# A change to a kernel

A Trainium2 kernel in raw Bass. Each change is traced through the code before it is run; then its result is given, and at the end why.

## The inputs

From the reference program:

~~~python
D_MODEL = 1024
BATCH = 1
SEQ = 512
DEPTH = 1
DEC_BATCH = 8
DEC_SEQ = 4
PAST_LEN = 2048
PAGE_SIZE = 128
ATTN_HEADS = 8
ATTN_KV_HEADS = 2
GROUP = ATTN_HEADS // ATTN_KV_HEADS
HEAD_DIM = 64
ATTN_WIDTH = ATTN_HEADS * HEAD_DIM
KV_WIDTH = ATTN_KV_HEADS * HEAD_DIM
WINDOW = 128
ROPE_THETA = 10000.0
GLA_HEADS = 4
GLA_KEY_WIDTH = D_MODEL // 2
GLA_VALUE_WIDTH = D_MODEL
GLA_DK = GLA_KEY_WIDTH // GLA_HEADS
GLA_DV = GLA_VALUE_WIDTH // GLA_HEADS
GLA_GATE_RANK = 16
GLA_GATE_NORMALIZER = 16.0
GLA_CHUNK = 16
N_GROUPS = 4
EXPERTS_PER_GROUP = 8
N_EXPERTS = N_GROUPS * EXPERTS_PER_GROUP
TOP_K_IN_GROUP = 2
EXPERT_FF = 256
EPS = 1e-6
IN_PROJ_WIDTH = ATTN_WIDTH + 2 * KV_WIDTH + 2 * GLA_KEY_WIDTH + 2 * GLA_VALUE_WIDTH + GLA_GATE_RANK + 2 * D_MODEL
kernel_name = 'hybrid_swa_gla_hmoe_step'
_drawn_inputs = setup_inputs
def setup_inputs(seed: int = 0) -> dict:
    key = jax.random.key(seed)
    ks = jax.random.split(key, 24)
    f32 = jnp.float32
    L = DEPTH
    def nrm(k, shape, scale):
        return jax.random.normal(k, shape, f32) * scale
    return {
        'x_prompt': nrm(ks[0], (BATCH, SEQ, D_MODEL), 1.0),
        'x_sample': nrm(ks[1], (DEC_BATCH, DEC_SEQ, D_MODEL), 1.0),
        'cache_win_k': nrm(ks[2], (L, DEC_BATCH, WINDOW, ATTN_KV_HEADS, HEAD_DIM), 1.0),
        'cache_win_v': nrm(ks[3], (L, DEC_BATCH, WINDOW, ATTN_KV_HEADS, HEAD_DIM), 1.0),
        'state_gla': nrm(ks[4], (L, DEC_BATCH, GLA_HEADS, GLA_DK, GLA_DV), 0.5),
        'norm_mix': 1.0 + nrm(ks[5], (L, D_MODEL), 0.02),
        'w_in': nrm(ks[6], (L, D_MODEL, IN_PROJ_WIDTH), D_MODEL ** -0.5),
        'w_gla_f2': nrm(ks[7], (L, GLA_GATE_RANK, GLA_KEY_WIDTH), GLA_GATE_RANK ** -0.5),
        'b_gla_f': nrm(ks[8], (L, GLA_KEY_WIDTH), 0.1),
        'gla_norm': 1.0 + nrm(ks[9], (L, GLA_DV), 0.02),
        'attn_sinks': nrm(ks[10], (L, ATTN_HEADS), 0.5),
        'w_proj_attn': nrm(ks[11], (L, ATTN_WIDTH, D_MODEL), ATTN_WIDTH ** -0.5),
        'w_proj_gla': nrm(ks[12], (L, GLA_VALUE_WIDTH, D_MODEL), GLA_VALUE_WIDTH ** -0.5),
        'w_out': nrm(ks[13], (L, D_MODEL, D_MODEL), D_MODEL ** -0.5),
        'norm_ffn': 1.0 + nrm(ks[14], (L, D_MODEL), 0.02),
        'w_router_group': nrm(ks[15], (L, D_MODEL, N_GROUPS), D_MODEL ** -0.5),
        'b_router_group': nrm(ks[16], (L, N_GROUPS), 0.01),
        'w_router_expert': nrm(ks[17], (L, D_MODEL, N_EXPERTS), D_MODEL ** -0.5),
        'b_router_expert': nrm(ks[18], (L, N_EXPERTS), 0.01),
        'w_exp_gate': nrm(ks[19], (L, N_EXPERTS, D_MODEL, EXPERT_FF), D_MODEL ** -0.5),
        'w_exp_up': nrm(ks[20], (L, N_EXPERTS, D_MODEL, EXPERT_FF), D_MODEL ** -0.5),
        'w_exp_down': nrm(ks[21], (L, N_EXPERTS, EXPERT_FF, D_MODEL), EXPERT_FF ** -0.5),
        'norm_final': 1.0 + nrm(ks[22], (D_MODEL,), 0.02),
    }
def setup_inputs(seed=0):
    import zlib
    import numpy as np
    out = dict(_drawn_inputs(seed))
    spreads = {}
    factors = {'gla_norm': 3.848,
     'attn_sinks': 8.0,
     'b_router_group': 14.817,
     'b_router_expert': 3.118,
     'norm_final': 7.961}
    for name, (base, spread) in spreads.items():
        noise = np.random.default_rng([zlib.crc32(name.encode()), seed]).standard_normal(out[name].shape)
        drawn = base * np.exp(spread * noise) if base else spread * noise
        out[name] = __import__('jax').numpy.asarray(drawn.astype(out[name].dtype))
    for name, factor in factors.items():
        out[name] = (out[name] * factor).astype(out[name].dtype)
    return out
~~~

## The kernel

This version passes the check below. Parts that the changes do not touch are left out, as marked.

~~~python
import concourse.bass as bass
from concourse import mybir
from contextlib import ExitStack
import numpy as np
D, NTOK, NPROMPT, NB = 1024, 544, 512, 5
KC = D // 128
AH, KVH, HD, M4 = 8, 2, 64, 4
GH, DK, DV = 4, 128, 256
DB, DS, WIN = 8, 4, 128
NE, NG, EPG, FF = 32, 4, 8, 256
EPS = 1e-6
HALF = NTOK // 2
# ... lines 13 to 60 left out
    at, where, cols = 0, {}, []
# ... lines 62 to 77 left out
def decoder_step(nc, a, o):
    F, R, I, BF = mybir.dt.float32, mybir.dt.float32r, mybir.dt.int32, mybir.dt.bfloat16
# ... lines 80 to 82 left out
    BASE = 16640
    H0 = BASE
    D0 = H0 + 40960
# ... lines 86 to 88 left out
    def at(name, shape, dt, offset):
        return nc.alloc_sbuf_tensor_at(name, shape, dt, offset=offset)
    def small(name, shape, dt=F):
        n = int(np.prod(shape[1:])) * (2 if dt == BF else 4)
        off = used[0]
# ... lines 94 to 100 left out
    SG = at("merge_gates", [128, KC, 2, NTOK], F, D0 + 52224)
    MTMP = at("merge_tmp", [128, 2, NTOK], F, H0 + 34816)
    MT = [at("mergedT_hi", [128, KC, NTOK], R, H0), at("mergedT_lo", [128, KC, NTOK], R, H0 + 17408)]
# ... lines 104 to 113 left out
    QT = at("attn_qT", [128, M4, NTOK], F, D0 + 58880)
# ... lines 115 to 127 left out
    ST = at("gla_state", [128, GH, DV], F, H0 + 34816)
# ... lines 129 to 137 left out
    AMT = at("gla_attnT", [128, GH, 128], F, D0 + 87296)
    S2 = [at(f"s_state_{g}", [128, 2, DB, DV], F, D0 + 17408 * (g + 1)) for g in range(2)]
    SMQ = at("s_q_masked", [128, GH, DB, 32], F, D0 + 82688)
# ... lines 141 to 147 stand in the diff
    W1 = W0 + 32768
    WGU = [at(f"expert_gate_up_{b}", [128, 2, 2, KC, FF], F, off) for b, off in enumerate((D0, D0 + 49152, H0))]
    WDN = [at(f"expert_down_{b}", [128, 2, 2, D], F, off) for b, off in enumerate((D0 + 32768, W1))]
    XG = [at(f"gathered_{u}", [128, D], F, H0 + 32768 + 4096 * u) for u in range(2)]
    H2 = at("h2_rows", [128, NB, D], F, W0)
    XT = [at(f"gatheredT_{u}", [128, KC, 128], F, W0 + 20480 + 4096 * u) for u in range(2)]
# ... lines 154 to 167 left out
    V0 = W0 + 13312
# ... lines 169 to 176 left out
    def cst(name):
        s, n = where[name]
        return CF[:, s:s + n]
# ... lines 180 to 185 left out
    V4 = at("s_gla_v", [128, 2, 128], F, E0 + 1536)
    GNC = small("gla_norm_columns", [128, 2])
    HT4 = small("s_hT", [128, KC, 32])
    MT4 = at("s_mergedT", [128, KC, 32], F, used[0] - 1024)
# ... lines 190 to 218 left out
    def late(name, shape, dt=F):
        off = late_used[0]
# ... lines 221 to 269 left out
    OUT_UNIT = 31
# ... lines 271 to 280 left out
        kind, j = KIND[u][0], KIND[u][1]
# ... lines 282 to 308 left out
    side = {}
    def slots(us):
        return [(u, i) for u in us for i in range(len(order(u)))]
    side[(2, 1)] = [("T", 4), ("CT", 0)]
    side[(2, 2)] = [("T", 0)]
    side[(2, 3)] = [("T", 1), ("CT", 1)]
    side[(2, 4)] = [("T", 2), ("F", 0), ("T", 3)]
# ... lines 316 to 331 stand in the diff
    side[dslots[14]].append(("SP", 0))
    side[dslots[20]] = [("SA", 0), ("OR", 0)]
    for g in range(2):
        side[dslots[21 + g]] = [("SO", g)]
        for q in range(2):
            side[dslots[23 + 2 * g + q]] = [("SU", g, q)]
    side[dslots[27]] = [("SS", 0)]
    for g in range(2):
        after = R_UNIT + 2 * g + 1
# ... lines 341 to 348 left out
    with ExitStack() as ctx:
        BANKS = ctx.enter_context(nc.psum_tensor("bank", [128, 8, 512], F))
        P = [BANKS[:, i, :] for i in range(8)]
# ... lines 352 to 361 left out
        main_mm = sem("main_mm")
# ... lines 363 to 368 left out
        sq_mm, sq_out, s_exp, s_norm, s_exp_in = (sem(n) for n in ("sq_mm", "sq_out", "s_exp", "s_norm", "s_exp_in"))
        sp_turned, sp_out, sv_mm, at_hi, at_lo = (sem(n) for n in ("sp_turned", "sp_out", "sv_mm", "at_hi", "at_lo"))
        sc_out = sem("sc_out")
# ... lines 372 to 375 left out
        (ga_mm, ga_out, gk_turned, gk_out, gat_turned, gat_out, gd_mm, go_out, gu_out) = (
            sem(n) for n in ("ga_mm", "ga_out", "gk_turned", "gk_out", "gat_turned", "gat_out", "gd_mm", "go_out", "gu_out"))
# ... lines 378 to 380 left out
        so_mm, so_out, skm_ready, su_mm, su_out = (sem(n) for n in ("so_mm", "so_out", "skm_ready", "su_mm", "su_out"))
# ... lines 382 to 386 left out
        sg_out, m_read, m_sum, mt_hi, mt_lo = (sem(n) for n in ("sg_out", "m_read", "m_sum", "mt_hi", "mt_lo"))
# ... lines 388 to 397 left out
        gathered = [sem("gathered0"), sem("gathered1")]
# ... lines 399 to 428 left out
        def _(sp):
            def load_x(bl):
                sp.dma_start(XS[0:rows(bl), bl, :], xrows(bl)).then_inc(x_in[bl], 16)
            load_x(4)
            load_x(0)
            sp.dma_start(NMIX[:], a["norm_mix"].partition_broadcast(128).rearrange("p a n -> p (a n)")).then_inc(norm_in, 16)
            sp.dma_start(CF[:, 0:128], a["tables"][:, 0:128]).then_inc(ident_in, 16)
            for bl in (1, 2, 3):
                load_x(bl)
            def load_unit(u):
                for dst, src in unit_loads(u):
                    sp.dma_start(dst, src).then_inc(raw_in[slot(u)], 16)
            def next_unit(u):
                if u >= 2:
                    sp.wait_ge(lo_done, u - 1)
                    if by_rows(u - 2):
                        sp.wait_ge(main_mm, STEP[(u - 2, 4)])
                load_unit(u)
            for u in range(NU - 2):
                next_unit(u)
                if u == 1:
                    sp.dma_start(CF[:, 128:NCONST], a["tables"][:, 128:NCONST]).then_inc(tables_in, 16)
            sp.wait_ge(main_mm, unit_done(OUT_UNIT - 1))
            sp.wait_ge(mt_lo, 16)
            for bl in range(NB):
                sp.dma_start(X2[0:rows(bl), bl, :], xrows(bl)).then_inc(x2_in, 16)
            for u in (NU - 2, NU - 1):
                next_unit(u)
            def load_gate_up(b, experts):
                for half, e in enumerate(experts):
                    for m, name in enumerate(("w_exp_gate", "w_exp_up")):
                        sp.dma_start(WGU[b][:, half, m, :, :].rearrange("p k n -> p (k n)"),
                                     expert_rows(name, e).rearrange("(p k) n -> p (k n)", k=KC)).then_inc(gate_up_in[b], 16)
            def load_down(b, experts):
                for half, e in enumerate(experts):
                    sp.dma_start(WDN[b][:, half, :, :], expert_rows("w_exp_down", e).rearrange("(j p) n -> p j n", p=128)).then_inc(down_in[b], 16)
# ... lines 465 to 468 left out
            sp.dma_start(NFFN[:], a["norm_ffn"].partition_broadcast(128).rearrange("p a n -> p (a n)")).then_inc(norm_in, 16)
            load_gate_up(0, pair(0))
            load_down(0, pair(0))
            load_gate_up(1, pair(1))
            sp.wait_ge(main_mm, unit_done(NU - 1))
# ... lines 474 to 479 stand in the diff
                    sp.wait_ge(gu_done, n - 1)
                    load_gate_up((n + 1) % 3, pair(n + 1))
                sp.wait_ge(dn_done, n - 1)
                load_down(n % 2, pair(n))
            sp.wait_ge(iters_ready, 2)
            turns = sp.value_load(ITI[0:1, 0:1], min_val=NFIX // 2, max_val=(NFIX + OVH) // 2)
            with sp.Fori(PEELED, turns) as i:
                for u in range(2):
                    experts = [sp.value_load(ETI[0:1, :, :].rearrange("o p h -> o (p h)")[:, bass.ds(4 * i + 2 * u + half, 1)],
                                             min_val=0, max_val=NE - 1) for half in range(2)]
                    sp.wait_ge(gu_done, 2 * i + u - 1)
                    load_gate_up((2 * PEELED + u) % 3, experts)
                    sp.wait_ge(dn_done, 2 * i + u - 1)
                    load_down(u, experts)
            sp.wait_ge(scattered[0], 16 * turns + 16)
            sp.wait_ge(scattered[1], 16 * turns + 16)
            for bl in range(NB):
                for k in range(2):
                    sp.dma_start(YI[2 * bl + k][0:rows(bl), :],
                                 tok_d[k * NTOK + bl * 128:k * NTOK + bl * 128 + rows(bl), :]).then_inc(x_in[bl], 16)
            for bl in range(NB):
                sp.wait_ge(out_rows, bl + 1)
                dst = o["y_prompt"][0, bl * 128:(bl + 1) * 128, :] if bl < 4 else o["y_sample"].rearrange("b t d -> (b t) d")
                sp.dma_start(dst, YI[2 * bl + 1][0:rows(bl), :]).then_inc(out_stored, 16)
            sp.wait_ge(out_stored, 16 * NB)
        @block.gpsimd
        def _(pool):
# ... lines 507 to 521 left out
            for m in range(M4):
                with nc.allow_non_contiguous_dma(reason="sinks of the sampled tokens' rows"):
                    pool.dma_start(SINKS[4 * m:4 * m + 4, :],
                                   a["attn_sinks"][0].rearrange("(g m) -> m g", m=M4)[m:m + 1, :].to_broadcast([4, 2])).then_inc(params_in, 16)
# ... lines 526 to 541 left out
            for g in range(2):
                for e in range(2):
                    pool.dma_start(S2[g][:, e], a["state_gla"][0, :, 2 * g + e].rearrange("b k v -> k b v")).then_inc(state_in[g], 16)
            pool.wait_ge(gu_out, 8)
            pool.dma_start(o["prompt_gla_state"][0, 0].rearrange("h k v -> k h v"), ST[:]).then_inc(pstate_stored, 16)
            for g in range(2):
                pool.wait_ge(su_out, 2 * g + 2)
                for e in range(2):
                    pool.dma_start(o["sample_gla_state"][0, :, 2 * g + e].rearrange("b k v -> k b v"), S2[g][:, e]).then_inc(state_stored[g], 16)
# ... lines 551 to 567 left out
            def gather(u, col):
                pool.indirect_dma_start(out=XG[u][:], out_offset=None, in_=h2_d,
                                        in_offset=bass.IndirectOffsetOnAxis(ap=col[:], axis=0),
                                        bounds_check=NTOK - 1, oob_is_err=False).then_inc(gathered[u], 16)
# ... lines 572 to 612 left out
        def _(pe):
            mm = nc.tensor.matmul
# ... lines 615 to 656 left out
            def main(u, s):
# ... lines 658 to 685 left out
                elif kind == "r" and first:
                    if j == 0 and s == 4:
                        pe.wait_ge(su_out, 4)
                    elif j == 0:
                        pe.wait_ge(sg_out, 4 * 6 + s + 1)
                    else:
                        pe.wait_ge(g_rows, POS[s] + 1)
                elif kind == "gate":
                    if j == 0:
                        pe.wait_ge(vg_out, NB + POS[s] + 1)
                    elif j < 7:
                        pe.wait_ge(sg_out, 4 * (j - 1) + s + 1)
                    else:
                        pe.wait_ge(g_rows, NB + POS[s] + 1)
                elif kind == "proj":
# ... lines 701 to 704 left out
                    elif j == 1:
                        pe.wait_ge(sg_out, 4 * KC)
                    else:
# ... lines 708 to 714 stand in the diff
                    ks0, ks = 4 * half, range(8 if kind == "kv" else 4)
                    if s == 4:
                        ins = sample_step((MT4 if kind == "out" else HT4)[:], sample_chunks(u), ks0, ks, first, last)
# ... lines 718 to 721 left out
                elif kind == "gate":
                    br = s // 2
                    ins = column_tile(u, (2 * br, 2 * br + 1), 256, 128 * br, 0, HTv, range(8), (s % 2,))
                else:
                    b0 = 4 if j % 2 == 0 else 0
# ... lines 727 to 743 left out
            def side_pe(step):
# ... lines 745 to 781 left out
                elif kind == "SQ":
# ... lines 783 to 785 left out
                    else:
                        pe.wait_ge(sq_out, n)
                    for bi in range(2):
                        b = 2 * n + bi
                        for g in range(2):
                            q = SQT[64 * g:64 * g + 64, b, :]
                            mm(P[5 + g][0:16, 160 * bi:160 * bi + 128], q, CKT[64 * g:64 * g + 64, b, :], start=True, stop=True)
                            ins = mm(P[5 + g][0:16, 160 * bi + 128:160 * bi + 160], q, KT[64 * g:64 * g + 64, NPROMPT:NTOK],
                                     start=True, stop=True)
# ... lines 795 to 800 stand in the diff
                    ins.then_inc(sp_turned, 1)
                elif kind == "SV":
                    pe.wait_ge(sp_out, 2)
# ... lines 804 to 812 left out
                elif kind == "SW":
                    pe.wait_ge(sp_out, 3)
                    for bh in range(2):
                        ins = nc.tensor.transpose(P[7][:, 256 + 128 * bh:384 + 128 * bh], SVR[:, bh, :], ident)
                    ins.then_inc(sv_mm, 1)
# ... lines 818 to 824 stand in the diff
                        pe.wait_ge(pt_out, n - 1)
                    k0, kn = (128 * (bl - 1), 256) if bl else (0, 128)
                    for m in range(2):
                        for g in range(2):
                            ins = mm(P[5 + g][:, 256 * m + 256 - kn:256 * m + 256],
                                     QT[64 * g:64 * g + 64, 2 * mh + m, 128 * bl:128 * bl + 128], KT[64 * g:64 * g + 64, k0:k0 + kn],
                                     start=True, stop=True)
# ... lines 832 to 837 stand in the diff
                        for m in range(M4):
                            ins = nc.tensor.transpose(P[5 + kt][:, 128 * m:128 * m + 128], SC[:, n % 2, m, 128 * kt:128 * kt + 128], ident)
                    ins.then_inc(qs_turned, 1)
                elif kind == "QV":
# ... lines 842 to 849 left out
                elif kind == "G":
                    st = step[2]
                    if st == 0:
# ... lines 853 to 869 left out
                        ins.then_inc(gk_turned, 1)
# ... lines 871 to 910 left out
                elif kind == "SO":
# ... lines 912 to 914 left out
                    for c in range(4):
                        mm(P[(7, 4)[n]][32 * c:32 * c + 32, 0:128], AMT4[32 * c:32 * c + 32, n, :], V4[32 * c:32 * c + 32, n, :],
                           start=True, stop=False, tile_position=(32 * c, 32 * c))
                    for b in range(DB):
                        for c in range(4):
                            ins = mm(P[(7, 4)[n]][32 * c:32 * c + 32, 0:128], SMQ[:, 2 * n + c // 2, b, :],
                                     S2[n][:, c // 2, b, 128 * (c % 2):128 * (c % 2) + 128],
                                     start=False, stop=(b == DB - 1), tile_position=(0, 32 * c))
                    ins.then_inc(so_mm, 1)
                elif kind == "SU":
                    g, q = n, step[2]
                    pe.wait_ge(skm_ready, g + 1)
                    pe.wait_ge(so_out, 2)
                    if 2 * g + q:
# ... lines 929 to 935 stand in the diff
                    pe.wait_ge(su_out, 4)
                    mm(P[7][:, 0:2], cst("same_head"), OSQ[:, 4, 0:2], start=True, stop=True).then_inc(ss_mm, 1)
                elif kind == "GT":
                    g, bl = n, step[2]
# ... lines 940 to 1018 left out
            pe.wait_ge(gathered[0], 16)
            turn_rows(0)
            def expert_pair(i, u):
# ... lines 1022 to 1037 left out
                pe.wait_ge(gathered[v], 16 * i + (16 if u == 0 else 32))
# ... lines 1039 to 1065 left out
        def _(act):
# ... lines 1067 to 1069 left out
            def square_x(bl):
# ... lines 1071 to 1076 left out
                A(RST[0:n, bl:bl + 1], SSQ[0:n, bl:bl + 1], ACT.Sqrt, bias=EPSC[0:n, :], scale=1.0 / D).then_inc(root, 1)
            def split_hi(u):
# ... lines 1079 to 1083 left out
                A(WS[:, slot(u), 0, 0:n], RAW[:, slot(u), 0:n], ACT.Copy).then_inc(hi_done, 1)
            def ht_hi(bl):
                n = rows(bl)
                for q in range(2):
                    act.wait_ge(h_turned, 2 * POS[bl] + q + 1)
                    turned = h_bank(bl, q)[:].rearrange("p (k n) -> p k n", k=4)[:, :, 0:n]
                    if bl == 4:
                        A(HT4[:, 4 * q:4 * q + 4, :], turned, ACT.Copy).then_inc(h4_out, 1)
                    A(HT[:, 0, 4 * q:4 * q + 4, 128 * bl:128 * bl + n], turned, ACT.Copy).then_inc(h_hi, 1)
# ... lines 1093 to 1102 left out
            def main(u, s):
# ... lines 1104 to 1107 left out
                if kind == "kv":
                    act.wait_ge(k_roped, POS[s] + 1)
                    if s == 4:
                        A(VT[0:32, 4, :], P[4][32:64, 0:128], ACT.Copy).then_inc(v_copied, 1)
                    else:
                        A(VT[:, s, :], P[s][:, 128:256], ACT.Copy).then_inc(v_copied, 1)
                elif kind == "qkg":
                    c = 2 * j + s
                    for hf in range(2):
                        A(QKG[:, c, HALF * hf:HALF * hf + HALF], P[2 * (c % 2) + hf][:, 0:HALF], ACT.Copy,
                          scale=float(DK) ** -0.5 if c < 4 else 1.0).then_inc(qg_out, 1)
                elif kind == "v":
                    if s == 4:
                        act.wait_ge(decay_ready, 1)
                        A(V4[:, j, :], P[4][:, 0:128], ACT.Copy).then_inc(vg_out, 1)
                    else:
                        if (j, s) == (0, 0):
                            act.wait_ge(sp_turned, 1)
                            act.wait_ge(sv_mm, 2)
                        A(VG[:, s, 512 * j:512 * j + 512], P[s][:], ACT.Copy).then_inc(vg_out, 1)
                elif kind == "r":
# ... lines 1129 to 1139 stand in the diff
                        if j == 0:
                            A(DUMMY[:], EPSC[:], ACT.Sqrt)
                    for bl in ((), (0,), (1,), (2, 4), (3,))[POS[s]]:
# ... lines 1143 to 1146 left out
            def square_half(j, bl):
# ... lines 1148 to 1152 left out
                if j:
                    act.wait_ge(half_sums, 1)
                    act.wait_ge(squares, 2 * NB + i + 1)
                    A(RST[0:n, bl:bl + 1], SSH[0:n, 1, bl:bl + 1], ACT.Sqrt, bias=SSB[0:n, bl:bl + 1], scale=1.0 / D).then_inc(root, 1)
            def side_act(step):
                kind, n = step[0], step[1]
                if kind == "T":
                    r = rows(n)
                    act.wait_ge(qk_turned, POS[n] + 1)
                    A(QT[:, :, 128 * n:128 * n + r], P[5][:, 0:M4 * r].rearrange("p (m t) -> p m t", m=4), ACT.Copy,
                      scale=float(HD) ** -0.5).then_inc(qk_out, 1)
                    A(KT[:, 128 * n:128 * n + r], P[6][:, 0:r], ACT.Copy).then_inc(qk_out, 1)
                    if n == 4:
                        act.wait_ge(qk_out, 2)
                        A(SQT[:].rearrange("p b (m t) -> p b m t", m=4), QT[:, :, NPROMPT:NTOK].rearrange("p m (b t) -> p b m t", t=DS),
                          ACT.Copy).then_inc(qk_out, 1)
                elif kind == "CT":
                    act.wait_ge(ck_turned, n + 1)
                    A(CKT[:, 4 * n:4 * n + 4, :], P[7][:].rearrange("p (b t) -> p b t", b=4), ACT.Copy).then_inc(ck_out, 1)
                elif kind == "F":
                    act.wait_ge(f_mm, 1)
                    act.wait_ge(k_roped, NB)
                    for hf in range(2):
                        A(FLT[:, HALF * hf:HALF * hf + HALF], P[(7, 4)[hf]][:, 0:HALF], ACT.Copy).then_inc(low_out, 1)
                elif kind == "ZA":
# ... lines 1178 to 1180 left out
                    A(ZT[:], ZT[:], ACT.Exp, scale=-1.0).then_inc(z_abs, 1)
# ... lines 1182 to 1188 left out
                elif kind == "ST":
                    act.wait_ge(sp_turned, 1)
                    A(PTO[:], P[5][:, 0:256], ACT.Copy).then_inc(sp_out, 1)
                    A(PTN[:], P[6][0:32, 0:256], ACT.Copy).then_inc(sp_out, 1)
                elif kind == "SV":
                    act.wait_ge(sv_mm, 1)
                    A(SVR[:], P[7][:, 0:256].rearrange("p (b n) -> p b n", b=2), ACT.Copy).then_inc(sp_out, 1)
# ... lines 1196 to 1201 left out
                elif kind == "QS":
                    act.wait_ge(qs_max, n + 1)
                    w = n % 2
                    k0 = 0 if n >= 2 else 128
# ... lines 1206 to 1215 left out
                elif kind == "QV":
                    bl, mh = n // 2, n % 2
                    act.wait_ge(qv_mm, n + 1)
                    A(AT[:, 0, 2 * mh:2 * mh + 2, 128 * bl:128 * bl + 128],
                      P[7][:, 0:256].rearrange("p (m t) -> p m t", m=2), ACT.Copy).then_inc(at_hi, 1)
                elif kind == "GP" or (kind == "G" and step[2] == 1 and n < 3):
# ... lines 1222 to 1224 left out
                    A(QD[:], QD[:], ACT.Exp, scale=1.0 / 16).then_inc(k_exp, 1)
                    if kind == "GP":
                        exp_b(0)
                if kind == "G":
                    st = step[2]
                    if st == 0:
                        act.wait_ge(gk_turned, n + 1)
                        A(KHR[:], P[6][:].rearrange("p (h t) -> p h t", h=GH), ACT.Copy).then_inc(gk_out, 1)
                    elif st == 1:
                        act.wait_ge(gat_turned, n + 1)
                        A(AMT[:], P[5][:].rearrange("p (h t) -> p h t", h=GH), ACT.Copy).then_inc(gat_out, 1)
# ... lines 1236 to 1336 left out
            for bl in range(NB):
# ... lines 1338 to 1341 left out
                A(RST[:, bl:bl + 1], SSQ[:, bl:bl + 1], ACT.Sqrt, bias=EPSC[:], scale=1.0 / D).then_inc(root, 1)
        @block.vector
        def _(dve):
# ... lines 1345 to 1355 left out
            def split_lo(u):
                dve.wait_ge(hi_done, u + 1)
                n = unit_size(u)
                V.tensor_tensor(WS[:, slot(u), 1, 0:n], RAW[:, slot(u), 0:n], WS[:, slot(u), 0, 0:n].bitcast(F), ALU.subtract).then_inc(lo_done, 1)
# ... lines 1360 to 1365 left out
            def ht_lo(bl):
                n = rows(bl)
                for q in range(2):
                    dve.wait_ge(h_hi, 2 * POS[bl] + q + 1)
                    part = HT[:, :, 4 * q:4 * q + 4, 128 * bl:128 * bl + n]
                    V.tensor_tensor(part[:, 1], h_bank(bl, q)[:].rearrange("p (k n) -> p k n", k=4)[:, :, 0:n],
                                    part[:, 0].bitcast(F), ALU.subtract).then_inc(h_lo, 1)
# ... lines 1373 to 1399 left out
            def main(u, s):
# ... lines 1401 to 1429 left out
                elif kind == "proj":
                    dve.wait_ge(main_mm, STEP[(u, s)])
                    dve.wait_ge(sg_out, 4 * KC)
                    if j:
                        dve.wait_ge(mt_hi, j)
                        dve.wait_ge(mt_lo, 2 * j)
# ... lines 1436 to 1449 stand in the diff
                            dve.wait_ge(x2_in, 16 * NB)
                        else:
                            dve.wait_ge(squares, 2 * NB)
# ... lines 1453 to 1475 left out
            def side_dve(step):
# ... lines 1477 to 1492 left out
                elif kind == "SQ":
# ... lines 1494 to 1501 left out
                    ins.then_inc(sq_out, 1)
                    if n == 3:
                        dve.wait_ge(sq_out, 4)
# ... lines 1505 to 1509 left out
                        V.tensor_tensor(SS[:], SS[:], SMX[:].unsqueeze(2).to_broadcast([16, 16, 160]), ALU.subtract).then_inc(s_exp_in, 1)
                elif kind == "SN":
# ... lines 1512 to 1515 left out
                    V.tensor_tensor(SS[:], SS[:], SSM[:].unsqueeze(2).to_broadcast([16, 16, 160]), ALU.mult).then_inc(s_norm, 1)
# ... lines 1517 to 1522 left out
                elif kind == "QS":
                    w, mh = n % 2, n % 2
                    k0 = 0 if n >= 2 else 128
                    dve.wait_ge(qs_mm, n + 1)
                    if n == 0:
                        dve.wait_ge(kv_stored, 16 * (2 + 2 * DB))
                    if n >= 2:
                        dve.wait_ge(qs_turned, n - 1)
                    for q in range(2):
                        ins = V.tensor_tensor(SC[:, w, 2 * q:2 * q + 2, k0:256],
                                              P[5 + q][:].rearrange("p (m k) -> p m k", m=2)[:, :, k0:256],
                                              cst("window")[:, k0:256].unsqueeze(1).to_broadcast([128, 2, 256 - k0]), ALU.add)
                    ins.then_inc(sc_out, 1)
                    dve.wait_ge(sc_out, n + 1)
                    link(V.tensor_reduce(MX[:, w, :], SC[:, w, :, k0:256], axis=AX.X, op=ALU.max))
                    sk = SINK[:].rearrange("p (g m) -> p g m", g=2)[:, :, 2 * mh:2 * mh + 2]
                    mx, esk = (t[:, w, :].rearrange("p (g m) -> p g m", g=2) for t in (MX, ESK))
# ... lines 1540 to 1545 stand in the diff
                    V.tensor_tensor(SC[:, w, :, k0:256], SC[:, w, :, k0:256],
                                    DEN[:, w, :].unsqueeze(2).to_broadcast([128, 4, 256 - k0]), ALU.mult).then_inc(qs_norm, 1)
                elif kind == "QV":
                    bl, mh = n // 2, n % 2
                    dve.wait_ge(at_hi, n + 2)
                    V.tensor_tensor(AT[:, 1, 2 * mh:2 * mh + 2, 128 * bl:128 * bl + 128],
                                    P[7][:, 0:256].rearrange("p (m t) -> p m t", m=2),
                                    AT[:, 0, 2 * mh:2 * mh + 2, 128 * bl:128 * bl + 128].bitcast(F), ALU.subtract).then_inc(at_lo, 1)
# ... lines 1554 to 1562 left out
                elif kind == "G":
                    st = step[2]
                    if st == 0:
# ... lines 1566 to 1568 left out
                        for i in range(4):
                            w = 32 * (i + 1)
                            pr = slice(32 * i, 32 * i + 32)
                            ins = V.tensor_tensor(AM[pr, :, 0:w], P[5][pr, :].rearrange("p (h s) -> p h s", h=GH)[:, :, 0:w],
                                                  cst("causal")[pr, 0:w].unsqueeze(1).to_broadcast([32, GH, w]), ALU.mult)
                        ins.then_inc(ga_out, 1)
                    elif st == 1:
                        if n < 3:
# ... lines 1577 to 1582 stand in the diff
                            h = 2 * (st - 2) + hh
                            src = bank[:, 256 * hh:256 * hh + 256]
                            if n == 0:
                                ins = V.tensor_copy(ST[:, h, :], src)
                            else:
                                ins = V.scalar_tensor_tensor(out=ST[:, h, :], in0=ST[:, h, :], scalar=EBL[:, h:h + 1], in1=src,
# ... lines 1589 to 1595 stand in the diff
                    V.tensor_tensor(SKH[:].rearrange("p h (b t) -> p h b t", t=DS), b4[:, :, :, DS - 1:DS].to_broadcast([128, GH, DB, DS]),
                                    b4, ALU.subtract).then_inc(s_arg, 1)
                    dve.wait_ge(s_exps, 1)
                    q4, k4 = QKG[:, 0:4, NPROMPT:NTOK], QKG[:, 4:8, NPROMPT:NTOK]
# ... lines 1600 to 1602 left out
                elif kind == "SA":
# ... lines 1604 to 1609 left out
                    V.tensor_tensor(AMT4[:], P[5][:, 0:64].rearrange("p (g t) -> p g t", g=2),
                                    cst("s_causalT").unsqueeze(1).to_broadcast([128, 2, 32]), ALU.mult).then_inc(sa_out, 1)
# ... lines 1612 to 1629 left out
                elif kind == "OR":
                    dve.wait_ge(params_in, 16 * NPARAMS)
                    V.tensor_tensor(WR[:], WR[:], NFC[:].unsqueeze(2).to_broadcast([128, KC, 36]), ALU.mult).then_inc(router_scaled, 1)
                    V.tensor_scalar(BEFORE[:], cst("causal"), -1.0, 1.0, ALU.mult, ALU.add)
                    V.memset(ONES[:], 1.0)
                    V.tensor_copy(HALFROW[:].rearrange("p (b e) -> p b e", b=NB), cst("half_row")[0:1, :].unsqueeze(1).to_broadcast([1, NB, NE]))
                    dve.wait_ge(o_squares, 16)
                    o_rstd(slice(0, 4), slice(0, 4), OSQ[:, 0:4], NB + 1)
# ... lines 1638 to 1643 stand in the diff
                    for e in range(2):
                        for b in range(4):
                            st = S2[g][:, e, 4 * q + b, :].rearrange("p (x v) -> p x v", x=2)
                            ins = V.scalar_tensor_tensor(out=st, in0=st, scalar=SEBL[:, 2 * g + e, 4 * q + b:4 * q + b + 1],
# ... lines 1648 to 1655 stand in the diff
                elif kind == "GT":
                    g, bl = n, step[2]
                    t = NB * g + POS[bl]
                    dve.wait_ge(gt_hi, t + 1)
                    for e in range(2):
                        out, turned = turned_half(GT[:, 1], t, g, bl, e)
                        upper = turned_half(GT[:, 0], t, g, bl, e)[0]
                        ins = V.scalar_tensor_tensor(out=out, in0=turned, scalar=GNC[:, e:e + 1], in1=upper.bitcast(F),
                                                     op0=ALU.mult, op1=ALU.subtract)
                    ins.then_inc(gt_lo, 1)
            def masked_k(g):
# ... lines 1667 to 1675 stand in the diff
                dve.wait_ge(root, n_root)
                link(V.reciprocal(ORS[:, bs, hs], ORS[:, bs, hs]))
            def k_ref(c, i):
                return LA[:, :, 128 * c + 32 * i + 15]
            def decays_arg(c):
# ... lines 1681 to 1688 left out
                V.tensor_tensor(QD[:].rearrange("p h (i t) -> p h i t", i=4), bq,
                                bq[:, :, :, 15:16].to_broadcast([128, GH, 4, 32]), ALU.subtract).then_inc(k_arg, 1)
            def decays_use(c):
                dve.wait_ge(k_exp, c + 1)
                for i in range(4):
                    w = 32 * (i + 1)
                    kv = [t[:, KOFF[i] * GH:(KOFF[i] + w) * GH].rearrange("p (h w) -> p h w", h=GH) for t in (KTL, KD)]
# ... lines 1696 to 1701 stand in the diff
                dve.wait_ge(b_exp, c + 1)
                V.tensor_tensor(KH[:], KH[:], QKG[:, 4:8, 128 * c:128 * c + 128], ALU.mult)
                V.tensor_tensor(QB[:], QB[:], QKG[:, 0:4, 128 * c:128 * c + 128], ALU.mult).then_inc(b_ready, 1)
            def run_units(us):
                for u in us:
                    for i, s in enumerate(order(u)):
# ... lines 1708 to 1730 left out
            V.tensor_tensor(RG[2][:], lg, per_token(R1["gmax"], NG), ALU.subtract).then_inc(l_exp_in, 1)
# ... lines 1732 to 1737 left out
            V.tensor_tensor(R1["d"][:], R1["v2"][:], R1["v1"][:], ALU.subtract).then_inc(l_exp_in, 1)
# ... lines 1739 to 1760 left out
            V.tensor_tensor(RANK[:], ranks, per_expert(cst("half_row")), ALU.subtract).then_inc(rank_read, 1)
# ... lines 1762 to 1894 left out
    given.update(tables=tables, rope=rope)
# ... lines 1896 to 1900 left out
~~~

## The check

Each version is built for the chip and then run in the instruction-level simulator with its race detector on. The run must end, and the outputs must be finite and agree with the reference within bounds. A version can fail by a data race, a semaphore race, a deadlock, NaN or inf, wrong values, a read of memory that it has not written, or a refusal by the build. The simulator fills memory that was never written with NaN and refuses most reads of bytes that still belong to an earlier tile. The race detector takes semaphore waits and drains, with what follows from them, as order. Queue order serves between TensorE's matmuls and transposes, except in the row-tile case below; on another engine it does not order a compute instruction's write after an earlier compute instruction's read, whatever the distance. It also counts as data races, when nothing orders them, two engines on one PSUM bank and 32-partition quadrant, reads included; two matmuls from different row tiles of one tiling mode into one bank and quadrant; and two Pool instructions in which different Q7 cores both read or both write the same 16 partitions, the cores being counted from each operand's start partition. A wait on an engine's compute instruction covers its earlier compute instructions. Most reads of SBUF or PSUM bytes last written under another tensor's name are refused, padding included.

## Change 1, to the kernel above

~~~diff
--- before.py
+++ after.py
@@ -141,7 +141,7 @@
     KHR4 = at("s_k_to_end_rows", [128, 2, 128], F, D0 + 86784)
     O4 = at("s_gla_out", [128, 2, 128], F, D0 + 87808)
     AMT4 = at("s_attnT", [128, 2, 32], F, D0 + 88832)
-    SKM = at("s_k_masked", [128, DB, 128], F, H0 + 34816)
+    SKM = [at(f"s_k_masked_{g}", [128, DB, 128], F, off) for g, off in enumerate((H0 + 34816, D0 + 73984))]
     RAW = at("w_raw", [128, 2, 2048], F, W0)
     WS = at("w_split", [128, 2, 2, 2048], R, W0 + 16384)
     X2 = at("x_after_mix", [128, NB, D], F, D0 + 81920)
@@ -316,16 +316,14 @@
     bslots, cslots, dslots = slots(range(3, V_UNIT)), slots(range(V_UNIT, 11)), slots(range(11, R_UNIT))
     for r in range(4):
         side[bslots[r]] = [("SQ", r), ("Z", r)]
-    side[bslots[4]] = [("SN", 0), ("ZA", 0)]
-    side[bslots[5]] = [("ZL", 0)]
-    side[bslots[6]] = [("ST", 0), ("ZS", 0)]
-    side[bslots[7]] = [("SV", 0), ("ZS", 1)]
-    side[cslots[0]] = [("SW", 0), ("QS", 0)]
-    side[cslots[1]] = [("QS", 1)]
-    for n in range(8):
-        side[cslots[2 * n + 2]] = [("QT", n)]
-        side[cslots[2 * n + 3]] = [("QV", n)] + ([("QS", n + 2)] if n < 6 else [])
-    side[cslots[19]] = [("GP", 0)]
+    side[bslots[4]] = [("SN", 0), ("ZA", 0), ("QS", 0)]
+    side[bslots[5]] = [("QS", 1), ("ZL", 0)]
+    side[bslots[6]] = [("ST", 0), ("QN", 0), ("ZS", 0)]
+    side[bslots[7]] = [("SV", 0), ("QT", 0), ("SW", 0), ("QN", 1), ("ZS", 1)]
+    for i, steps in enumerate(("V0 S2", "T1", "V1 S3", "N2", "T2 N3", "V2 S4", "T3", "V3 S5", "N4", "T4 N5", "V4 S6", "T5", "V5 S7", "N6",
+                               "T6 N7", "V6", "T7", "V7")):
+        side[cslots[i]] = [("Q" + step[0], int(step[1])) for step in steps.split()]
+    side[cslots[18]] = [("GP", 0)]
     for n in range(4):
         for st in range(5):
             side[dslots[5 * n + st]] = [("G", n, st)]
@@ -474,6 +472,8 @@
             sp.wait_ge(x2_out, 2 * NB)
             load_gate_up(2, pair(2))
             sp.wait_ge(rows_ready, 2)
+            for u in range(2):
+                sp.wait_ge(gathered[u], 16)
             load_down(1, pair(1))
             for n in range(2, 2 * PEELED):
                 if n + 1 < 2 * PEELED:
@@ -708,7 +708,12 @@
                         pe.wait_ge(m_read, 2 * (j - 1))
                 elif kind == "out":
                     if u == OUT_UNIT and s == 4:
-                        pe.wait_ge(mt_lo, 16)
+                        pe.wait_ge(mt_lo, KC)
+                        pe.wait_ge(m_read, 2 * KC - 2)
+                    elif u == OUT_UNIT and s in (0, 2):
+                        pe.wait_ge(m_read, 2 * KC - 1 + s // 2)
+                    elif u == OUT_UNIT + 1 and s == 4:
+                        pe.wait_ge(mt_lo, 2 * KC)
                     elif j == 1 and first:
                         pe.wait_ge(y4_out, 1) if s == 4 else pe.wait_ge(x2_out, NORM_ORDER.index(s) + 1)
                 if by_rows(u):
@@ -795,6 +800,7 @@
                     ins.then_inc(sq_mm, 1)
                 elif kind == "ST":
                     pe.wait_ge(s_norm, 1)
+                    pe.wait_ge(sc_out, 2)
                     for c in range(16):
                         nc.tensor.transpose(P[5][:, 16 * c:16 * c + 16], SS[:, c, 0:128], ident[0:16, 0:16])
                         ins = nc.tensor.transpose(P[6][0:32, 16 * c:16 * c + 16], SS[:, c, 128:160], ident[0:16, 0:16])
@@ -818,7 +824,7 @@
                 elif kind == "QS":
                     bl, mh = n // 2, n % 2
                     if n == 0:
-                        pe.wait_ge(sp_out, 2)
+                        pe.wait_ge(sq_out, 4)
                     else:
                         pe.wait_ge(sc_out, n)
                     if n >= 2:
@@ -832,6 +838,8 @@
                     ins.then_inc(qs_mm, 1)
                 elif kind == "QT":
                     bl = n // 2
+                    if n == 0:
+                        pe.wait_ge(sp_out, 2)
                     pe.wait_ge(qs_norm, n + 1)
                     pe.wait_ge(sc_out, min(n + 2, 8))
                     for kt in range(0 if bl else 1, 2):
@@ -929,7 +937,7 @@
                         pe.wait_ge(su_out, 2 * g + q)
                     for b in range(4):
                         for c in range(4):
-                            ins = mm(P[4 + c][:, 128 * b:128 * b + 128], SKM[32 * c:32 * c + 32, 4 * q + b, :], V4[32 * c:32 * c + 32, g, :],
+                            ins = mm(P[4 + c][:, 128 * b:128 * b + 128], SKM[g][32 * c:32 * c + 32, 4 * q + b, :], V4[32 * c:32 * c + 32, g, :],
                                      start=True, stop=True, tile_position=(32 * c, 0))
                     ins.then_inc(su_mm, 1)
                 elif kind == "SS":
@@ -1129,11 +1137,11 @@
                     r = P[4][:, 0:128] if s == 4 else P[s][:]
                     A(r, r, ACT.Silu).then_inc(r_silu, 1)
                 elif kind == "gate":
-                    A(SG[:, j, s // 2, HALF * (s % 2):HALF * (s % 2) + HALF], P[s][:, 0:HALF], ACT.Sigmoid).then_inc(sg_out, 1)
+                    A(SG[:, j, s // 2, HALF * (s % 2):HALF * (s % 2) + HALF], P[s][:, 0:HALF], ACT.Tanh, scale=0.5).then_inc(sg_out, 1)
                 elif kind == "proj":
                     act.wait_ge(m_sum, j + 1)
-                    A(MT4[:, j, :], MTMP[:, 0, NPROMPT:NTOK], ACT.Copy)
-                    A(MT[0][:, j, :], MTMP[:, 0, :], ACT.Copy).then_inc(mt_hi, 1)
+                    A(MT4[:, j, :], MTMP[:, 0, NPROMPT:NTOK], ACT.Copy, scale=0.5)
+                    A(MT[0][:, j, :], MTMP[:, 0, :], ACT.Copy, scale=0.5).then_inc(mt_hi, 1)
                 elif kind == "out":
                     if s == 4:
                         A(Y4[:, j, :], P[4][:, 0:128], ACT.Copy).then_inc(y4_out, 1)
@@ -1436,14 +1444,16 @@
                     b0 = 4 if j % 2 == 0 else 0
                     for br in range(2):
                         for hf in range(2):
-                            ins = V.tensor_tensor(MTMP[:, br, HALF * hf:HALF * hf + HALF], P[b0 + 2 * br + hf][:, 0:HALF],
-                                                  SG[:, j, br, HALF * hf:HALF * hf + HALF], ALU.mult)
+                            ins = V.scalar_tensor_tensor(out=MTMP[:, br, HALF * hf:HALF * hf + HALF],
+                                                         in0=SG[:, j, br, HALF * hf:HALF * hf + HALF], scalar=1.0,
+                                                         in1=P[b0 + 2 * br + hf][:, 0:HALF], op0=ALU.add, op1=ALU.mult)
                         ins.then_inc(m_read, 1)
                     dve.wait_ge(m_read, 2 * j + 2)
                     V.tensor_tensor(MTMP[:, 0, :], MTMP[:, 0, :], MTMP[:, 1, :], ALU.add).then_inc(m_sum, 1)
                     dve.wait_ge(m_sum, j + 1)
                     dve.wait_ge(mt_hi, j + 1)
-                    V.tensor_tensor(MT[1][:, j, :], MTMP[:, 0, :], MT[0][:, j, :].bitcast(F), ALU.subtract).then_inc(mt_lo, 2)
+                    V.scalar_tensor_tensor(out=MT[1][:, j, :], in0=MTMP[:, 0, :], scalar=0.5, in1=MT[0][:, j, :].bitcast(F),
+                                           op0=ALU.mult, op1=ALU.subtract).then_inc(mt_lo, 2)
                 elif kind == "out":
                     if s == 4:
                         if j == 0:
@@ -1540,6 +1550,9 @@
                     link(V.tensor_tensor(mx, mx, sk, ALU.max))
                     V.tensor_tensor(esk, sk, mx, ALU.subtract)
                     V.tensor_scalar(NMX[:, w, :], MX[:, w, :], -1.0, None, ALU.mult).then_inc(qs_max, 1)
+                elif kind == "QN":
+                    w = n % 2
+                    k0 = 0 if n >= 2 else 128
                     dve.wait_ge(qs_exp, n + 1)
                     link(V.tensor_tensor(DEN[:, w, :], SUM[:, w, :], ESK[:, w, :], ALU.add))
                     link(V.reciprocal(DEN[:, w, :], DEN[:, w, :]))
@@ -1577,6 +1590,8 @@
                             decays_arg(n + 1)
                             decays_use(n + 1)
                     elif st in (2, 3):
+                        if st == 3 and n < 3:
+                            to_end_arg(n + 1)
                         dve.wait_ge(gd_mm, 2 * n + st - 1)
                         bank = P[6] if st == 2 else P[7]
                         for hh in range(2):
@@ -1589,7 +1604,6 @@
                                                              op0=ALU.mult, op1=ALU.add)
                         ins.then_inc(gu_out, 1)
                     elif n < 3:
-                        to_end_arg(n + 1)
                         to_end_use(n + 1)
                 elif kind == "SP":
                     b4 = LA[:, :, NPROMPT:NTOK].rearrange("p h (b t) -> p h b t", t=DS)
@@ -1638,6 +1652,7 @@
                 elif kind == "SO":
                     if n == 0:
                         masked_k(0)
+                        masked_k(1)
                 elif kind == "SU":
                     g, q = n, step[2]
                     dve.wait_ge(su_mm, 2 * g + q + 1)
@@ -1648,8 +1663,6 @@
                                                          in1=BANKS[:, 4 + 2 * e:6 + 2 * e, 128 * b:128 * b + 128],
                                                          op0=ALU.mult, op1=ALU.add)
                     ins.then_inc(su_out, 1)
-                    if (g, q) == (0, 1):
-                        masked_k(1)
                 elif kind == "SS":
                     dve.wait_ge(ss_mm, 1)
                     o_rstd(slice(4, 5), slice(0, 2), P[7][:, 0:2].unsqueeze(1), NB + 2)
@@ -1667,9 +1680,7 @@
                 if g == 0:
                     dve.wait_ge(sk_out, 1)
                     dve.wait_ge(pstate_stored, 16)
-                else:
-                    dve.wait_ge(su_mm, 2)
-                V.tensor_tensor(SKM[:], KHR4[:, g, :].unsqueeze(1).to_broadcast([128, DB, 128]),
+                V.tensor_tensor(SKM[g][:], KHR4[:, g, :].unsqueeze(1).to_broadcast([128, DB, 128]),
                                 cst("row_batch").unsqueeze(2).to_broadcast([128, DB, 128]), ALU.mult).then_inc(skm_ready, 1)
             def o_rstd(bs, hs, sums, n_root):
                 V.tensor_scalar(OSQ[:, bs, hs], sums, 1.0 / DV, EPS, ALU.mult, ALU.add).then_inc(variance, 1)
@@ -1696,6 +1707,8 @@
                     V.tensor_tensor(kv[0], kv[1], QKG[:, 4:8, 128 * c:128 * c + w], ALU.mult)
                 V.tensor_tensor(QTL[:], QD[:], QKG[:, 0:4, 128 * c:128 * c + 128], ALU.mult).then_inc(kq_ready, 1)
             def to_end_arg(c):
+                if c:
+                    dve.wait_ge(gk_turned, c)
                 b = LA[:, :, 128 * c:128 * c + 128]
                 V.tensor_tensor(KH[:], b[:, :, 127:128].to_broadcast([128, GH, 128]), b, ALU.subtract).then_inc(b_arg, 1)
             def to_end_use(c):
~~~

### Trace

1. Hunks, in order.
- SKM becomes two tensors [128, 8, 128] F, 4096 bytes per partition: H0+34816 and D0+73984.
- The schedule tables move QS/QT/QV/SW, split QN off QS, and move GP to cslots[18].
- SP gains waits on `gathered[u]` before `load_down(1, ...)`.
- PE `out` waits become mt_lo 8, m_read 14/15/16 and mt_lo 16.
- PE ST gains sc_out 2. QS 0 waits sq_out 4, QT 0 waits sp_out 2 (banks 5, 6).
- SU reads SKM[g].
- ACT gate is Tanh with scale 0.5; the merge copies take scale 0.5.
- DVE merge: (SG+1)*P into MTMP, then 0.5*MTMP minus hi.
- DVE QN branch; `to_end_arg` moved to st 3 with a gk_turned wait.
- `masked_k(1)` moves from SU (0,1) to SO 0, and its su_mm wait is dropped.

2. Gate arithmetic. sigmoid(x) = 0.5(1 + tanh(x/2)). DVE forms (tanh+1)*P for both branches and adds them. ACT writes 0.5*MTMP to MT[0] and MT4, and DVE writes 0.5*MTMP - MT[0] to MT[1]. The product has SBUF in0 and one PSUM input, which is within VectorE's single PSUM tensor input. The arithmetic closes.

3. `out` waits. Each proj j adds 2 to m_read and 2 to mt_lo. Proj 6 (even) uses banks 4 to 7 and proj 7 uses banks 0 to 3. OUT_UNIT with s=4 writes P[4]: m_read 14 covers j=0..6. Its four K chunks need j=0..3, which is mt_lo 8 = KC. s=0 waits m_read 15 (banks 0, 1 read) and s=2 waits 16 (banks 2, 3 read). OUT_UNIT+1 at s=4 waits mt_lo 16, all chunks. If s=1 follows s=0 and s=3 follows s=2, this closes; `order` itself is left out.

4. Attention schedule. String: V0 S2 | T1 | V1 S3 | N2 | T2 N3 | V2 S4 | T3 | V3 S5 | N4 | T4 N5 | V4 S6 | T5 | V5 S7 | N6 | T6 N7 | V6 | T7 | V7. Eighteen entries, so GP at index 18 is free. First trips: QS 0 in bslots[4] after SQ 3; QS 1 waits sc_out 1; ST waits sc_out 2, so banks 5 and 6 are read before the turns; QT 0 waits sp_out 2, after ACT has read ST's output. T1 waits sc_out 3, supplied by S2 one slot before. Middle: S4 needs pt_out 3, from T2 one slot before; T4 needs sc_out 6, from S5. Last: T6 and T7 need sc_out 8, from S7 in slot 12. DVE S3 needs qs_turned 2, from T1. No cycle among the printed waits. Where SC and SS lie is left out, so their overlap cannot be judged.

5. `to_end_arg(n+1)` overwrites KH at st 3 after `gk_turned >= n+1`. PE's G n st 0 supplies that value after its turns of chunk n, so the overwrite follows the last printed use. `to_end_use` stays at st 4. Closed as far as printed.

6. SP's `gathered[u] >= 16` asks for the first gather of each u. PE itself waits `gathered[0], 16` before consuming it, and no printed wait makes those first gathers need `load_down(1, ...)`. No deadlock shows.

7. New SKM[1] placement. Whose bytes are D0+73984..78080? QT ends at D0+58880+8704 = D0+67584: clear. S2[1] runs D0+34816..51200: clear. SMQ starts at D0+82688: clear. SG is [128, 8, 2, 544] F at D0+52224, 34816 bytes, ending at D0+87040. Each j takes 2*544*4 = 4352 bytes, and 52224 + 5*4352 = 73984. SKM[1] therefore sits exactly on SG[:, 5], covering 4096 of its 4352 bytes.

8. Is SG[:, 5] idle while SKM[1] lives? PE's waits number the gates in order: j=0 waits vg_out, j below 7 waits `sg_out, 4 * (j - 1) + s + 1`, and r with j=0 waits `4 * 6 + s + 1`. So gates 0 to 6 precede r, four steps each: 28 slots, matching dslots[0..27] over units 11 to R_UNIT-1. Gate 5 is unit 16, dslots[20..23]; gate 6 is dslots[24..27]. ACT writes, in slot 20+s, `A(SG[:, j, s // 2, HALF * (s % 2):...], P[s][:, 0:HALF], ACT.Tanh, ...)` at byte 1088*s of the j=5 area.
SKM[1] is written by DVE in SO 0 at dslots[21] and read by PE in SU (1, 0) and (1, 1) at dslots[25] and [26]. The lifetimes overlap.

9. Does something order the two writers? `masked_k(0)` waits sk_out 1 and pstate_stored 16; the latter follows gu_out 8, which the G 3 steps supply by slot 18. `masked_k(1)` adds no wait now. None of these is an ACT gate-5 completion. In the other direction, ACT's gate writes follow main_mm of slots 20 to 23. PE first meets skm_ready at SU (0, 0) in slot 23 with value 1, which covers only `masked_k(0)`; value 2 is asked for at slot 25. So ACT's writes for s=1 and s=2 (bytes 1088..3264) have no printed order with DVE's write of SKM[1]. The wait lines of SO on PE and ACT's SO branch are left out. Even if one of those ordered something, step 10 applies.

10. With a favourable order, do the data survive? PE's gate 6 at s=0 waits sg_out 21, which forces ACT's gate 5, s=0 write before slot 25. If ACT wrote after DVE, SU (1, 0) reads tanh values under the SG name, where SKM[1][:, 0..] was expected. If DVE wrote after ACT, proj 5 on DVE reads SG[:, 5] with masked keys in it. Both cannot hold their data in the same bytes. The old code kept one SKM at H0+34816, outside SG, and refilled it after su_mm 2, so this conflict is new.

11. The H0+34816 buffer still follows pstate_stored, because ST lies there. MTMP is there too, but it comes with proj, after r's su_out 4. Closed. SU (1, q) waits skm_ready 2, supplied by the second masked_k, so the count is right.

12. Weighing. Steps 2 to 6 leave no printed fault. Steps 7 to 10 show SKM[1] sharing SG[:, 5] while ACT fills it. The first trouble is the unordered pair, DVE's `masked_k(1)` write against ACT's gate-5 Tanh writes. The refused read or wrong values would come later, at SU (1, 0) or proj 5. The forecast is a data race in SBUF at D0+73984.

Verdict before the run: it fails with a data race (chance of passing: 4 in 100).

### Result

The version failed with a data race.

~~~text
RaceCondition: Single-core race (core 0)
WRITE(s_k_masked_1_100) without proper synchronization with prior op WRITE(merge_gates_54) which is Activation instruction #238, but this WRITE is only synchronized with Activation instructions through #237.
Prior Instruction I-6078 : ACT Activation wait:S[main_mm]>=64 out=[dt.float32@merge_gates_54_set+5440:[[8704, 128], [1, 272]]] in=[dt.float32@bank_set:[[4096, 128], [1, 272]], 0, 0.5, 0] func=ActivationFunctionType.Tanh  update:S[sg_out]++1
Current Instruction I-7035 : DVE TensorTensor out=[dt.float32@s_k_masked_1_100_set:[[1024, 128], [1, 1024]]] in=[dt.float32@s_k_to_end_rows_96_set+128:[[256, 128], [0, 8], [1, 128]], dt.float32@tables_151_set+288:[[2240, 128], [1, 8], [0, 128]]] op=AluOpType.mult  update:S[skm_ready]++1
~~~

## Trying a fix

Steps 7 to 9 found this. Offset 5440 = 5 * 1088 elements is gate 5 at `s // 2 = 0`, `s % 2 = 0`, byte D0+73984. ACT #238 is that Tanh; DVE I-7035 is `masked_k(1)`. The second buffer needs bytes idle from its write through `SU`.

~~~diff
--- before.py
+++ after.py
@@ -142,5 +142,5 @@
     O4 = at("s_gla_out", [128, 2, 128], F, D0 + 87808)
     AMT4 = at("s_attnT", [128, 2, 32], F, D0 + 88832)
-    SKM = [at(f"s_k_masked_{g}", [128, DB, 128], F, off) for g, off in enumerate((H0 + 34816, D0 + 73984))]
+    SKM = [at(f"s_k_masked_{g}", [128, DB, 128], F, off) for g, off in enumerate((H0 + 34816, D0 + 82688))]
     RAW = at("w_raw", [128, 2, 2048], F, W0)
     WS = at("w_split", [128, 2, 2, 2048], R, W0 + 16384)
@@ -1651,7 +1651,5 @@
                     o_rstd(slice(0, 4), slice(0, 4), OSQ[:, 0:4], NB + 1)
                 elif kind == "SO":
-                    if n == 0:
-                        masked_k(0)
-                        masked_k(1)
+                    masked_k(n)
                 elif kind == "SU":
                     g, q = n, step[2]
@@ -1681,4 +1679,6 @@
                     dve.wait_ge(sk_out, 1)
                     dve.wait_ge(pstate_stored, 16)
+                else:
+                    dve.wait_ge(so_mm, 2)
                 V.tensor_tensor(SKM[g][:], KHR4[:, g, :].unsqueeze(1).to_broadcast([128, DB, 128]),
                                 cst("row_batch").unsqueeze(2).to_broadcast([128, DB, 128]), ALU.mult).then_inc(skm_ready, 1)
~~~

D0+82688 to D0+86784 is exactly SMQ, inside gate 7's area. `so_mm` 2 follows SMQ's last printed reads, and KHR4 starts just above. Gate 7 follows `SU` in PE's queue, so ACT's `main_mm` wait covers both the keys' write and reads. `SO` 1 supplies `skm_ready` 2 before `SU` (1, 0). The risks are a left-out tenant of these bytes, or a later fault in the merge; a pass is likely. Chance of passing: 84 in 100.

The patched version passed the check.

The run confirms that the second key buffer on `SMQ`'s bytes, written behind `so_mm` 2, meets no fault in this check; the patched version was not run on a chip. It cures the fault: no gate-5 byte is shared. Both buffers and the dropped `su_mm` wait stay. Given up is filling both in `SO` 0. The attention and merge hunks were not tested alone.

## Why change 1 failed

Two engines that write the same bytes need an order from semaphore waits or drains, or from what follows from them; queue order on each engine gives none between them. The rule is the check's, and the overlap is arithmetic from the code. Before the change, the single `SKM` lay outside `SG`. A chip would be harmed (not run): the gate is needed until proj 5 and the keys until SU (1, 1). The Trainium skill's architecture overview calls unsynchronised access to the same memory a real hazard.

The trace in hindsight. Steps 7 to 9 decided it: the byte sum, the overlapping lifetimes and the missing order recount correctly. Step 9 is incomplete, since it names the writes "for s=1 and s=2" as unordered. The message reports s=0, and the 4096 bytes also take in the first 832 bytes of s=3. Step 3 rested on the left-out `order`, step 4 left SC and SS open, and step 9 left open what SO waits for on PE and ACT. The failing run settles that no such line orders DVE's write after #238. The patched version keeps the hunks that steps 2 to 6 judge and passes, so those hunks meet no fault in this check; the left-out lines remain unseen.

To carry over. When a buffer is placed at a new offset, compare its byte range with that of every tensor placed by offset, down to the index it overlaps. Then compare when each side is written and last read, and look for the order between them.
